# A change to a kernel

A Trainium2 kernel in Tile. Each change is traced through the code before it is run; then its result is given, and at the end why.

## The reference

~~~python
import jax, jax.numpy as jnp
from jax import lax
import numpy as np
D_MODEL = 1024
BATCH = 1
SEQ = 2048
DEPTH = 1
CHUNK = 64
Q_BLOCK = 128
N_HEADS = 8
D_LATENT = D_MODEL // 8
V_HEAD_DIM = 64
ATTN_WIDTH = N_HEADS * V_HEAD_DIM
IDX_HEADS = 8
IDX_DIM = 64
TOPK_MAX = 256
POOL_WINDOWS = (2, 4, 8, 16)
N_POOL_GROUPS = 4
POOL_WIDTH = D_MODEL // 2
POOL_GROUP = POOL_WIDTH // N_POOL_GROUPS
ROPE_THETA = 500000.0
ROPE_FRACTION = 4
D_FF = 11 * D_MODEL // 4
CONV_WIDTH = 3
LN_EPS = 1e-5
ALPHA = (2.0 * DEPTH) ** 0.25
BETA = (8.0 * DEPTH) ** -0.25
PROJ_SIZES = (N_HEADS * D_LATENT,
              D_LATENT,
              IDX_HEADS * IDX_DIM,
              IDX_HEADS,
              IDX_DIM,
              POOL_WIDTH,
              2 * D_MODEL)
PROJ_WIDTH = sum(PROJ_SIZES)
PROJ_SPLITS = tuple(int(v) for v in np.cumsum(PROJ_SIZES)[:-1])
kernel_name = "hybrid_sparse_pool_convffn_deepnorm"
def layer_norm(x, g, b):
    xf = x.astype(jnp.float32)
    mu = jnp.mean(xf, axis=-1, keepdims=True)
    var = jnp.mean(jnp.square(xf - mu), axis=-1, keepdims=True)
    return ((xf - mu) * lax.rsqrt(var + LN_EPS)).astype(x.dtype) * g + b
def rope_cos_sin(positions, dim):
    half = dim // ROPE_FRACTION // 2
    inv_freq = ROPE_THETA ** (-jnp.arange(half, dtype=jnp.float32) / half)
    ang = positions.astype(jnp.float32)[..., None] * inv_freq
    return jnp.cos(ang), jnp.sin(ang)
def apply_partial_rope(x, cos, sin):
    half = cos.shape[-1]
    r = 2 * half
    if x.ndim == 4:
        cos, sin = cos[:, :, None, :], sin[:, :, None, :]
    cos, sin = cos.astype(x.dtype), sin.astype(x.dtype)
    x1, x2 = x[..., :half], x[..., half:r]
    return jnp.concatenate([x1 * cos - x2 * sin, x2 * cos + x1 * sin, x[..., r:]], axis=-1)
def sparse_indexed_attention(q, k_lat, v_lat, q_idx, w_idx, k_idx):
    B, S, H, DL = q.shape
    topk = min(TOPK_MAX, S // 4)
    n_blocks = S // Q_BLOCK
    key_chunk = jnp.arange(S) // CHUNK
    attn_scale = DL ** -0.5
    idx_scale = IDX_DIM ** -0.5
    head_w_scale = IDX_HEADS ** -0.5
    gather = jax.vmap(lambda table, ids: table[ids])
    def one_block(blk):
        start = blk * Q_BLOCK
        qb = lax.dynamic_slice_in_dim(q, start, Q_BLOCK, axis=1)
        qib = lax.dynamic_slice_in_dim(q_idx, start, Q_BLOCK, axis=1)
        wib = lax.dynamic_slice_in_dim(w_idx, start, Q_BLOCK, axis=1)
        q_chunk = (start + jnp.arange(Q_BLOCK)) // CHUNK
        admissible = key_chunk[None, :] <= q_chunk[:, None]
        rel = jax.nn.relu(jnp.einsum('bqhd,bsd->bqhs', qib, k_idx).astype(jnp.float32) * idx_scale)
        idx_score = jnp.einsum('bqh,bqhs->bqs', wib.astype(jnp.float32) * head_w_scale, rel)
        idx_score = jnp.where(admissible[None], idx_score, -jnp.inf)
        _, sel = lax.top_k(idx_score, topk)
        valid = (sel // CHUNK) <= q_chunk[None, :, None]
        k_sel = gather(k_lat, sel)
        v_sel = gather(v_lat, sel)
        s = jnp.einsum('bqhd,bqkd->bqhk', qb, k_sel).astype(jnp.float32) * attn_scale
        s = jnp.where(valid[:, :, None, :], s, -jnp.inf)
        p = jax.nn.softmax(s, axis=-1).astype(v_sel.dtype)
        return jnp.einsum('bqhk,bqkd->bqhd', p, v_sel)
    out = lax.map(one_block, jnp.arange(n_blocks))
    return jnp.transpose(out, (1, 0, 2, 3, 4)).reshape(B, S, H, DL)
def multiscale_pool(u, w_pool, pool_scale):
    B, S, _ = u.shape
    cs = jnp.cumsum(u.astype(jnp.float32), axis=1)
    t = jnp.arange(S)
    means = []
    for g, w in enumerate(POOL_WINDOWS):
        csg = cs[..., g * POOL_GROUP:(g + 1) * POOL_GROUP]
        lagged = jnp.pad(csg, ((0, 0), (w, 0), (0, 0)))[:, :S]
        count = jnp.minimum(t + 1, w).astype(jnp.float32)[None, :, None]
        means.append((csg - lagged) / count)
    pooled = jnp.concatenate(means, axis=-1).astype(u.dtype) - u
    grouped = pooled.reshape(B, S, N_POOL_GROUPS, POOL_GROUP)
    mixed = jnp.einsum('bsgc,gcd->bsgd', grouped, w_pool).reshape(B, S, POOL_WIDTH)
    return mixed * pool_scale
def conv_ffn(x, conv_w, conv_b, w_up, w_down):
    h = x @ w_up
    h = lax.conv_general_dilated(h, conv_w[:, None, :], window_strides=(1,),
                                 padding=[(CONV_WIDTH - 1, 0)],
                                 dimension_numbers=('NWC', 'WIO', 'NWC'),
                                 feature_group_count=2 * D_FF) + conv_b
    gate, val = jnp.split(h, 2, axis=-1)
    return (jax.nn.silu(gate) * val) @ w_down
def setup_inputs(seed: int = 0) -> dict:
    key = jax.random.key(seed)
    ks = jax.random.split(key, 18)
    def nrm(k, shape, scale):
        return jax.random.normal(k, shape, jnp.float32) * scale
    x = nrm(ks[0], (BATCH, SEQ, D_MODEL), 1.0)
    offsets = jax.random.randint(ks[1], (BATCH, 1), 0, 4096, dtype=jnp.int32)
    positions = (offsets + jnp.arange(SEQ, dtype=jnp.int32)[None, :]).astype(jnp.int32)
    return {
        "x": x,
        "positions": positions,
        "w_in": nrm(ks[2], (DEPTH, D_MODEL, PROJ_WIDTH), D_MODEL ** -0.5),
        "w_uv": nrm(ks[3], (DEPTH, N_HEADS, D_LATENT, V_HEAD_DIM), D_LATENT ** -0.5),
        "w_attn_branch": nrm(ks[4], (DEPTH, ATTN_WIDTH, D_MODEL), ATTN_WIDTH ** -0.5),
        "w_pool": nrm(ks[5], (DEPTH, N_POOL_GROUPS, POOL_GROUP, POOL_GROUP), POOL_GROUP ** -0.5),
        "pool_scale": 1.0 + nrm(ks[6], (DEPTH, POOL_WIDTH), 0.1),
        "w_pool_branch": nrm(ks[7], (DEPTH, POOL_WIDTH, D_MODEL), POOL_WIDTH ** -0.5),
        "w_out": nrm(ks[8], (DEPTH, D_MODEL, D_MODEL), BETA * D_MODEL ** -0.5),
        "ln1_g": 1.0 + nrm(ks[9], (DEPTH, D_MODEL), 0.02),
        "ln1_b": nrm(ks[10], (DEPTH, D_MODEL), 0.02),
        "conv_w": nrm(ks[11], (DEPTH, CONV_WIDTH, 2 * D_FF), CONV_WIDTH ** -0.5),
        "conv_b": nrm(ks[12], (DEPTH, 2 * D_FF), 0.01),
        "w_ffn_up": nrm(ks[13], (DEPTH, D_MODEL, 2 * D_FF), D_MODEL ** -0.5),
        "w_ffn_down": nrm(ks[14], (DEPTH, D_FF, D_MODEL), BETA * D_FF ** -0.5),
        "ln2_g": 1.0 + nrm(ks[15], (DEPTH, D_MODEL), 0.02),
        "ln2_b": nrm(ks[16], (DEPTH, D_MODEL), 0.02),
    }
def reference(x, positions, w_in, w_uv, w_attn_branch, w_pool, pool_scale, w_pool_branch,
              w_out, ln1_g, ln1_b, conv_w, conv_b, w_ffn_up, w_ffn_down, ln2_g, ln2_b):
    B, S, _ = x.shape
    cos_q, sin_q = rope_cos_sin(positions, D_LATENT)
    cos_i, sin_i = rope_cos_sin(positions, IDX_DIM)
    for l in range(DEPTH):
        proj = x @ w_in[l]
        q, c_kv, q_idx, w_idx, k_idx, pool_in, gate_logits = jnp.split(proj, PROJ_SPLITS, axis=-1)
        q = apply_partial_rope(q.reshape(B, S, N_HEADS, D_LATENT), cos_q, sin_q)
        k_lat = apply_partial_rope(c_kv, cos_q, sin_q)
        q_idx = apply_partial_rope(q_idx.reshape(B, S, IDX_HEADS, IDX_DIM), cos_i, sin_i)
        k_idx = apply_partial_rope(k_idx, cos_i, sin_i)
        attn = sparse_indexed_attention(q, k_lat, c_kv, q_idx, w_idx, k_idx)
        attn = jnp.einsum('bshd,hde->bshe', attn, w_uv[l]).reshape(B, S, ATTN_WIDTH)
        branch_a = attn @ w_attn_branch[l]
        branch_b = multiscale_pool(pool_in, w_pool[l], pool_scale[l]) @ w_pool_branch[l]
        gate_a, gate_b = jnp.split(jax.nn.sigmoid(gate_logits), 2, axis=-1)
        mixed = (gate_a * branch_a + gate_b * branch_b) @ w_out[l]
        x = layer_norm(ALPHA * x + mixed, ln1_g[l], ln1_b[l])
        ffn = conv_ffn(x, conv_w[l], conv_b[l], w_ffn_up[l], w_ffn_down[l])
        x = layer_norm(ALPHA * x + ffn, ln2_g[l], ln2_b[l])
    return x
_drawn_inputs = setup_inputs
def setup_inputs(seed=0):
    import zlib
    import numpy as np
    out = dict(_drawn_inputs(seed))
    spreads = {}
    factors = {'ln1_g': 2.723, 'ln1_b': 2.801, 'conv_b': 8.0, 'ln2_g': 2.865, 'ln2_b': 2.858}
    for name, (base, spread) in spreads.items():
        noise = np.random.default_rng([zlib.crc32(name.encode()), seed]).standard_normal(out[name].shape)
        drawn = base * np.exp(spread * noise) if base else spread * noise
        out[name] = __import__('jax').numpy.asarray(drawn.astype(out[name].dtype))
    for name, factor in factors.items():
        out[name] = (out[name] * factor).astype(out[name].dtype)
    return out
~~~

## The kernel

This version passes the check below. Parts that the changes do not touch are left out, as marked.

~~~python
import math
from contextlib import ExitStack
import concourse.bass as bass
import concourse.tile as tile
from concourse import mybir
from concourse.masks import make_identity
from concourse._compat import with_exitstack
F32 = mybir.dt.float32
F32R = mybir.dt.float32r
BF16 = mybir.dt.bfloat16
F16 = mybir.dt.float16
I32 = mybir.dt.int32
AF = mybir.ActivationFunctionType
OP = mybir.AluOpType
PSUM = bass.MemoryType.PSUM
S, D = 2048, 1024
P = 128
NB = S // P
G = 512
NG = S // G
RB = G // P
DC = D // P
H, DL, VD = 8, 128, 64
IH, ID = 8, 64
TOPK = 256
PW = 512
WINDOWS = (2, 4, 8, 16)
HALO = 16
DFF = 2816
NF = DFF // P
EPS = 1e-5
ALPHA = 2.0 ** 0.25
C_Q, C_KV, C_IDX, C_POOL, C_GA, C_GB = 0, 1024, 1024, 1736, 2248, 3272
W_IDX = 712
ROT = 16
FREQS = [500000.0 ** (-i / ROT) for i in range(ROT)]
TWO_PI = (6.28125, 0.0019350051879882812, 3.019813448190689e-07, 1.0253376273028358e-11)
MAGIC = 12582912.0
PI32 = 3.1415925
NEG = -3e38
MASKED = -1e30
ULP = 0.6 * 2.0 ** -23
SCALE = DL ** -0.5
SPLIT = (0, 256, 448, 448, 640, 768, 896, 1024)
LAG = 2
LEAD = 2.5
SLACK = 3.0
NPRE = 2
OFF = (4,)
PB = 0
FW = ()
DG = 2
DQ = 0
MS = 'vector'
FIN = 1
GROUPS = ((0, 1), (2,), (3,))
P1AT = (2, 2)
P1N = 1
NFIRST = 1
FINE = "fine"
PAUSE = "pause"
GRAIN = 1
RATE = 0.75
CAP = 1.5
EARLY = 2
SWITCH = "A--"
NSH = (12, 4)
TAIL = ("DPP", "A--", "APV", "D--", "A--", "D--", "A--", "D--")
SCAN = 1.04
def drain(gen):
    for _ in gen:
        pass
class Clocks:
    def __init__(self):
        self.pe = self.dve = self.act = self.pool = 0.0
        self.work = {"dve": 0.0, "act": 0.0, "pool": 0.0}
    def slowest(self):
        return max(self.dve, self.act)
    def backlog(self):
        return self.slowest() - self.pe
class Paced:
    def __init__(self, engine, which, clocks):
        self._e, self._w, self._c = engine, which, clocks
    def __getattr__(self, name):
        f = getattr(self._e, name)
        if not callable(f) or name == "dma_start":
            return f
        def call(*args, **kw):
# ... lines 89 to 112 left out
    def __init__(self, nc, clocks):
        self.tensor = Paced(nc.tensor, "pe", clocks)
        self.vector = Paced(nc.vector, "dve", clocks)
        self.scalar = Paced(nc.scalar, "act", clocks)
        self.gpsimd = Paced(nc.gpsimd, "pool", clocks)
        self.sync = nc.sync
class Share:
    def __init__(self, gen, steps, of):
        self.gen, self.rate, self.credit, self.done = gen, steps / of, 0.0, False
    def tick(self):
        self.credit += self.rate
        while self.credit > 0 and not self.done:
            self.credit -= 1
            self.step()
    def step(self):
        try:
            next(self.gen)
        except StopIteration:
            self.done = True
    def flush(self):
        while not self.done:
            self.step()
class Weights:
    def __init__(self, k, specs, pool=True, first=False):
        self.k, self.specs, self.pool, self.first = k, specs, pool, first
        self.raw, self.parts, self.off = {}, {}, ()
    def load(self, i):
        if i < len(self.specs) and i not in self.raw:
            tiles = []
            for ap in self.specs[i]:
                t = self.k.raw(list(ap.shape))
                self.k.nc.sync.dma_start(t, ap)
                tiles.append(t)
            self.raw[i] = tiles
    def load_one(self, i, n):
        ap = self.specs[i][n]
        t = self.k.raw(list(ap.shape))
        self.k.nc.sync.dma_start(t, ap)
        return t
    def split(self, i, pool=None):
        pool = self.pool and i not in self.off if pool is None else pool
        if i < len(self.specs) and i not in self.parts:
            self.load(i)
            self.parts[i] = [self.k.split_new(t, pool=pool or self.first and (i, n) != (0, 0))
                             for n, t in enumerate(self.raw[i])]
            self.raw[i] = None
    def get(self, i, ahead=2):
        self.split(i)
        for j in range(1, ahead + 1):
            self.load(i + j)
        self.split(i + 1)
        return self.parts.pop(i)
class Kern:
    def __init__(self, ctx, tc, a, out):
# ... lines 167 to 169 left out
        self.const = ctx.enter_context(tc.tile_pool(name="const", bufs=1))
        self.big = ctx.enter_context(tc.tile_pool(name="big", bufs=42))
        self.mid = ctx.enter_context(tc.tile_pool(name="mid", bufs=8))
        self.sm = ctx.enter_context(tc.tile_pool(name="sm", bufs=4))
        self.p1 = ctx.enter_context(tc.tile_pool(name="p1", bufs=4, space=PSUM))
        self.p2 = ctx.enter_context(tc.tile_pool(name="p2", bufs=2, space=PSUM))
        self.dram = ctx.enter_context(tc.tile_pool(name="dram", bufs=1, space=bass.MemoryType.DRAM))
        self.n = 0
        self.credit = self.seen = 0.0
    def _name(self, s):
        self.n += 1
        return f"{s}{self.n}"
    def T(self, shape, dt=F32):
        return self.big.tile(shape, dt, tag="s4", name=self._name("b"))
    def raw(self, shape):
        return self.T(shape)
    def M(self, shape, dt=F32):
        return self.mid.tile(shape, dt, tag="s2", name=self._name("m"))
    def C(self, shape, dt=F32, name="c"):
        n = self._name(name)
        return self.const.tile(shape, dt, tag=n, name=n)
    def sml(self, shape, dt=F32, tag="t", bufs=None):
        return self.sm.tile(shape, dt, tag=tag, name=self._name(tag), bufs=bufs)
    def PS1(self, shape=(P, 512)):
        return self.p1.tile(list(shape), F32, tag="p1", name=self._name("p1_"))
    def PS2(self, shape=(P, 1024)):
        return self.p2.tile(list(shape), F32, tag="p2", name=self._name("p2_"))
    def DT(self, shape, dt=F32, name="d"):
        n = self._name(name)
        return self.dram.tile(shape, dt, tag=n, name=n)
    def split(self, hi, lo, src, pool=False):
        nc = self.nc
        if pool:
            nc.gpsimd.tensor_scalar(hi, src, 1.0, 1.0, op0=OP.mult, op1=OP.mult)
            nc.gpsimd.tensor_tensor(lo, src, hi.bitcast(F32), op=OP.subtract)
        else:
            nc.scalar.activation(hi, src, AF.Copy)
            nc.vector.tensor_tensor(lo, src, hi.bitcast(F32), op=OP.subtract)
    def split_new(self, src, pool=False):
        hi, lo = self.T(list(src.shape), F32R), self.T(list(src.shape), F32R)
        self.split(hi, lo, src, pool)
        return hi, lo
    def mm3(self, ps, ah, al, bh, bl, first, last):
        mm = self.nc.tensor.matmul
        mm(ps, ah, bh, start=first, stop=False)
        mm(ps, ah, bl, start=False, stop=False)
        mm(ps, al, bh, start=False, stop=last)
    def store(self, dst, src):
        self.stores.append((dst, src))
    def after(self, n, f):
        if n == 0:
            f()
        else:
            self.late.append([n, f])
    def flush(self):
        while self.late:
            self.late.pop(0)[1]()
# ... lines 227 to 249 left out
    def run_to_end(self, gen):
        for step in gen:
            self.turn(step)
    def settle(self):
        for _ in range(2):
            for dst, src in self.older:
                self.nc.sync.dma_start(dst, src)
            self.older, self.stores = self.stores, []
    def tables(self):
        nc = self.nc
        posf = self.M([NB, P])
        nc.vector.tensor_copy(posf, self.posi)
        inv = self.C([P, ROT], name="inv")
        for i, f in enumerate(FREQS):
            nc.gpsimd.memset(inv[:, i:i + 1], f)
        pp = self.PS1()
        nc.tensor.transpose(pp[:, :NB], posf, self.ident[:NB, :NB])
        pos = self.C([P, NB], name="pos")
        nc.vector.tensor_copy(pos, pp[:, :NB])
        self.cos = self.C([P, NB, ROT], name="cos")
        self.sin = self.C([P, NB, ROT], name="sin")
        n = NB * ROT
        ang = self.M([P, NB, ROT])
        nc.vector.tensor_tensor(ang, pos.unsqueeze(2).to_broadcast([P, NB, ROT]),
                                inv[:, None, :].to_broadcast([P, NB, ROT]), op=OP.mult)
        ang = ang.rearrange("p b r -> p (b r)")
        kf = self.M([P, n])
        for s in (2.0 ** 21, 2.0 ** 10, 1.0):
            nc.vector.tensor_scalar(kf, ang, 1.0 / (2 * math.pi * s), MAGIC, op0=OP.mult, op1=OP.add)
            nc.vector.tensor_scalar(kf, kf, MAGIC, None, op0=OP.subtract)
            for c in TWO_PI:
                nc.vector.scalar_tensor_tensor(ang, kf, -c * s, ang, op0=OP.mult, op1=OP.add)
        for tab, shift in ((self.sin, 0.0), (self.cos, math.pi / 2)):
            r = self.M([P, n])
            nc.vector.tensor_scalar(r, ang, shift, None, op0=OP.add)
            nc.vector.tensor_scalar(kf, r, PI32, -2 * math.pi, op0=OP.is_gt, op1=OP.mult)
            nc.vector.tensor_tensor(r, r, kf, op=OP.add)
            nc.vector.tensor_scalar(r, r, PI32, -PI32, op0=OP.min, op1=OP.max)
            nc.scalar.activation(tab.rearrange("p b r -> p (b r)"), r, AF.Sin)
        sc = self.M([4, P])
        nc.sync.dma_start(sc, self.a["pool_scale"].rearrange("o (g p) -> (o g) p", p=P))
        nc.tensor.transpose(pp[:, 16:20], sc, self.ident[:4, :4])
        nc.vector.tensor_copy(self.pscale, pp[:, 16:20])
        wp = self.T([P, 4, P])
        nc.sync.dma_start(wp, self.a["w_pool"][0].rearrange("g c d -> c g d"))
        self.wpool = self.C([P, 2, 4, P], F32R, name="wpool")
        self.split(self.wpool[:, 0], self.wpool[:, 1], wp)
    def setup(self):
        nc = self.nc
        self.ident = self.C([P, P], name="ident")
        make_identity(self.tc.nc, self.ident)
        self.mhalf = self.C([P, 1], name="mhalf")
        nc.gpsimd.memset(self.mhalf, -0.5)
        self.ws = self.C([P, NB, IH], name="ws")
        self.kst = self.C([P, S], F32R, name="kst")
        self.halo = self.C([P, 4, HALO], name="halo")
        nc.gpsimd.memset(self.halo, 0.0)
        self.rcount = self.C([P, HALO], name="rcount")
        for t in range(HALO):
            nc.gpsimd.memset(self.rcount[:, t:t + 1], 1.0 / (t + 1))
        self.pscale = self.C([P, 4], name="pscale")
        self.d_cv = [self.DT([G, DL], name="cv") for _ in range(NG)]
        self.d_xT = [[self.DT([P, 2, 2, G], name="xT") for _ in range(DC // 2)] for _ in range(NG)]
        self.d_qi = [self.DT([P, IH * ID], name="qi") for _ in range(NB)]
        self.d_kT = [self.DT([P, G], name="kT") for _ in range(NG)]
        self.d_q = [self.DT([P, H, G], name="q") for _ in range(NG)]
        self.d_gm = [self.DT([P, DC, 2, G], name="gm") for _ in range(NG)]
        self.d_msk = [self.DT([P, P * (b + 1)], BF16, name="msk") for b in range(NB)]
        self.d_at = [self.DT([P, 4, G], name="at") for _ in range(NG)]
        self.d_x1 = [self.DT([P, D], name="x1") for _ in range(NB)]
        self.I = {}
        w = self.a["w_in"][0]
        def cols(c0, n):
            v = w[:, c0:c0 + n].rearrange("(k p) c -> p k c", p=P)
            return [v[:, 0:4], v[:, 4:8]]
        wpb = self.a["w_pool_branch"][0].rearrange("(k p) c -> p k c", p=P)
        specs = []
        self.wi = Weights(self, [cols(C_IDX, 256), cols(C_IDX + 256, 256), cols(C_IDX + 512, 200)], pool=False,
                          first=True)
        for g in range(NG):
            specs += [cols(C_POOL + 256 * c, 256) for c in range(2)]
            specs += [cols(C_Q + 256 * c, 256) for c in range(4)]
            specs += [cols(C_GA + 256 * j, 256) for j in range(4)]
            for j in range(4):
                specs += [cols(C_GB + 256 * j, 256), [wpb[:, :, 256 * j:256 * j + 256]]]
        self.ab = Weights(self, specs)
        self.nab = len(specs) // NG
    def load_x(self, g, parts=1):
        self.xr[g] = [self.T([P, D]) for _ in range(RB)]
        self.load_x_part(g, 0, D // parts)
    def load_x_part(self, g, c0, c1):
        for rb, t in enumerate(self.xr[g]):
            self.nc.sync.dma_start(t[:, c0:c1], self.a["x"][0, (g * RB + rb) * P:(g * RB + rb + 1) * P, c0:c1])
    def transpose_rows(self, rows, out, banks=2):
        for c in range(DC // 2):
            if banks == 1:
                hi, lo = self.T([P, 2, G], F32R), self.T([P, 2, G], F32R)
                for i in range(2):
                    ps = self.PS1()
                    for rb in range(RB):
                        d0 = (2 * c + i) * P
                        self.nc.tensor.transpose(ps[:, rb * P:(rb + 1) * P], rows[rb][:, d0:d0 + P], self.ident)
                    self.split(hi[:, i], lo[:, i], ps)
                out.append((hi, lo))
# ... lines 354 to 356 left out
            for i in range(2):
                for rb in range(RB):
                    d0 = (2 * c + i) * P
                    self.nc.tensor.transpose(ps[:, i, rb * P:(rb + 1) * P], rows[rb][:, d0:d0 + P], self.ident)
            out.append(self.split_new(ps))
            yield 0.9
    def pre_transpose(self, g, pairs):
        out = []
        gen = self.transpose_rows(self.xr.pop(g), out)
        for _ in range(pairs):
            next(gen)
        self.early = (out, gen, pairs)
    def transpose_ahead(self, g, use):
        if self.early is None:
            self.pre_transpose(g, 1)
        (self.xt, gen, n), self.early = self.early, None
        for c in range(DC // 2):
            if c + 1 >= n:
                next(gen, None)
            use(c)
            for i, t in enumerate(self.xt[c]):
                self.store(self.d_xT[g][c][:, i], t.bitcast(F32))
            yield
    def load_parts(self, g, pairs):
        for c in pairs:
            parts = self.T([P, 2, G], F32R), self.T([P, 2, G], F32R)
            for i, t in enumerate(parts):
                self.nc.sync.dma_start(t.bitcast(F32), self.d_xT[g][c][:, i])
            self.xr.setdefault(g, []).append(parts)
    def proj_t(self, ps, w, c0, pairs=range(DC // 2)):
        for dc in (2 * c + i for c in pairs for i in range(2)):
            xh, xl = self.xt[dc // 2]
            wh, wl = w[dc // 4]
            i, j = dc % 2, dc % 4
            self.mm3(ps, wh[:, j, c0:c0 + P], wl[:, j, c0:c0 + P], xh[:, i], xl[:, i], dc == 0, dc == DC - 1)
            if i and dc + 1 < DC and (dc // 2) % GRAIN == GRAIN - 1:
                yield FINE
    def proj_r(self, ps, w, rb, n, pairs=range(DC // 2)):
        r = slice(rb * P, (rb + 1) * P)
        for dc in (2 * c + i for c in pairs for i in range(2)):
            xh, xl = self.xt[dc // 2]
            wh, wl = w[dc // 4]
            i, j = dc % 2, dc % 4
            self.mm3(ps, xh[:, i, r], xl[:, i, r], wh[:, j, :n], wl[:, j, :n], dc == 0, dc == DC - 1)
            if i and dc + 1 < DC and (dc // 2) % GRAIN == GRAIN - 1:
                yield FINE
# ... lines 403 to 421 left out
    def proj_index(self, g, done):
        nc = self.nc
        rows = [self.T([P, 704]) for _ in range(RB)]
        self.rows[g] = rows
        for c in range(3):
            if g == 0:
                self.wi_parts.append(self.wi.get(c))
            w = self.wi_parts[c]
            n = 256 if c < 2 else 200
            if c == 0:
                accs = [self.PS1() for _ in range(RB)]
                def use(pair):
                    for rb in range(RB):
                        drain(self.proj_r(accs[rb][:, :256], w, rb, 256, [pair]))
                yield from self.transpose_ahead(g, use)
                if g + 1 < NG:
                    self.load_x(g + 1)
                else:
                    self.ab.split(0)
                    self.load_parts(0, range(NFIRST))
            for rb in range(RB):
                if c == 0:
                    ps = accs[rb]
                else:
                    if (c, rb) == P1AT and g + 1 < NG:
                        self.pre_transpose(g + 1, P1N)
                    ps = self.PS1()
                    yield from self.proj_r(ps[:, :n], w, rb, n)
                b = g * RB + rb
                if c < 2:
                    nc.scalar.activation(rows[rb][:, c * 256:(c + 1) * 256], ps[:, :256], AF.Copy)
                else:
                    nc.scalar.activation(rows[rb][:, 512:640], ps[:, :128], AF.Copy)
                    nc.scalar.activation(rows[rb][:, 640:704], ps[:, 136:200], AF.Copy)
                    nc.scalar.activation(self.ws[:, b], ps[:, 128:136], AF.Copy, scale=IH ** -0.5)
                yield 2.6
            if c == 0 and g == 0:
                self.tables()
            if c == 1 and done:
                done()
    def finish_index(self, g):
        nc = self.nc
        rows = self.rows.pop(g)
        krs, kds = self.M([P, RB, DL]), self.M([P, RB, 2, ID])
        for rb in range(RB):
            b = g * RB + rb
            r = rows[rb]
            self.store(self.d_cv[g][rb * P:(rb + 1) * P, :], r[:, :DL])
            kr = krs[:, rb]
            self.rope((kr[:, 0:16], kr[:, 16:32]), (r[:, 0:16], r[:, 16:32]),
                      self.cos[:, b], self.sin[:, b], [P, ROT])
            nc.scalar.activation(kr[:, 32:], r[:, 32:DL], AF.Copy)
            v = r[:, 128:704].rearrange("p (h d) -> p h d", d=ID)
            cb = self.cos[:, b, ::2][:, None, :].to_broadcast([P, 9, 8])
            sb = self.sin[:, b, ::2][:, None, :].to_broadcast([P, 9, 8])
            self.rope((v[:, :, 0:8], v[:, :, 8:16]), (v[:, :, 0:8], v[:, :, 8:16]), cb, sb, [P, 9, 8])
            self.store(self.d_qi[b], r[:, 128:640])
            kd = kds[:, rb]
            nc.vector.tensor_copy(kd, r[:, 640:704][:, None, :].to_broadcast([P, 2, ID]))
        def transposes():
            self.keys(g, krs, kds)
        return transposes
    def keys(self, g, krs, kds):
# ... lines 485 to 487 left out
        for rb in range(RB):
            nc.tensor.transpose(pk[:, rb * P:(rb + 1) * P], krs[:, rb], self.ident)
            nc.tensor.transpose(pi[:, rb * P:(rb + 1) * P], kds[:, rb].rearrange("p a d -> p (a d)"), self.ident)
        kT = self.M([P, G])
        nc.scalar.activation(kT, pk, AF.Copy)
# ... lines 493 to 522 left out
    def store_q(self):
        g, c, rows = self.qpend.pop(0)
        for i in range(2):
            ps = self.PS1()
            for rb in range(RB):
                self.nc.tensor.transpose(ps[:, rb * P:(rb + 1) * P], rows[:, rb, i * DL:(i + 1) * DL], self.ident)
            t = self.M([P, G])
            self.nc.scalar.activation(t, ps, AF.Copy)
            self.nc.scalar.dma_start(self.d_q[g][:, 2 * c + i], t)
# ... lines 532 to 560 left out
        def first():
            nc.gpsimd.tensor_copy(self.halo[:, k], u[:, G:])
            add()
        def add():
            cur, s = st["cur"], st["s"]
            nxt = self.T([P, HALO + G])
            lo = HALO - (win - 2 * s)
            nc.gpsimd.tensor_tensor(nxt[:, lo:], cur[:, lo:], cur[:, lo - s:HALO + G - s], op=OP.add)
            st["cur"], st["s"] = nxt, 2 * s
        def last():
            add() if k else first()
            self.fins.append([FIN, less])
        def less():
            cur = st["cur"]
            p = self.M([P, G])
            nc.vector.scalar_tensor_tensor(p, cur[:, HALO:], 1.0 / win, u[:, HALO:], op0=OP.mult, op1=OP.subtract)
            if g == 0:
                t = self.sml([P, HALO], tag="head")
                nc.gpsimd.tensor_tensor(t[:, :win], cur[:, HALO:HALO + win], self.rcount[:, :win], op=OP.mult)
                nc.gpsimd.tensor_tensor(p[:, :win], t[:, :win], u[:, HALO:HALO + win], op=OP.subtract)
            t = self.T([P, 2, G], F32R)
            self.split(t[:, 0], t[:, 1], p)
            self.pooled.append(t)
        return [first] * (k > 0) + [add] * (k - 1) + [last]
    def lazy_step(self):
        for f in self.fins:
            f[0] -= 1
        if self.fins and self.fins[0][0] <= 0:
            self.fins.pop(0)[1]()
        if self.lazy:
            self.lazy.pop(0)()
# ... lines 592 to 604 left out
    def proj_gates(self, g):
# ... lines 606 to 618 left out
                def gate(dst=self.d_gm[g][:, 2 * j + i, 0], ps=ps):
                    ga = self.M([P, G])
                    nc.scalar.activation(ga, ps, AF.Sigmoid)
                    nc.scalar.dma_start(dst, ga)
                self.after(DG, gate)
                yield 5.2
        for j in range(4):
# ... lines 626 to 636 left out
            for i in range(2):
                ps = self.PS1()
                yield from self.proj_t(ps, w, i * P)
                def gate(ps=ps):
                    gb = self.M([P, G])
                    nc.scalar.activation(gb, ps, AF.Sigmoid)
                    gates.append(gb)
                self.after(DG, gate)
                yield 5.2
            if j == 3 and g + 1 < NG:
                self.load_parts(g + 1, range(NPRE, DC // 2))
            if j == 3 and g + 1 == NG:
                self.scores_to(1)
            (wh, wl), = self.ab.get(base + 5 + 2 * j)
            for i in range(2):
# ... lines 652 to 659 left out
                nc.vector.tensor_tensor(gates[i], ps, gates[i], op=OP.mult)
                self.store(self.d_gm[g][:, 2 * j + i, 1], gates[i])
                if j == 3 and g + 1 == NG:
                    self.scores_to(2 * i + 2)
                yield 2.6
    def index_scores(self, g):
# ... lines 666 to 668 left out
        def load(b):
            rows[b] = self.M([P, IH * ID])
            nc.sync.dma_start(rows[b], self.d_qi[b])
        def double(b):
            qd = doubled[b] = self.T([P, IH, 2, ID])
            nc.vector.tensor_copy(qd, rows.pop(b).rearrange("p (h d) -> p h d", d=ID)[:, :, None, :]
                                  .to_broadcast([P, IH, 2, ID]))
        def prepare(b):
            qd = doubled.pop(b)
            ps = self.PS2([P, IH, P])
            for h in range(IH):
                nc.tensor.transpose(ps[:, h], qd[:, h].rearrange("p a d -> p (a d)"), self.ident)
            parts[b] = self.split_new(ps)
        load(blocks[0])
        yield PAUSE
        double(blocks[0])
        yield PAUSE
        prepare(blocks[0])
        yield PAUSE
        for b in blocks:
            N = P * (b + 1)
            more = b + 1 in blocks
            if more:
                load(b + 1)
            qh, ql = parts.pop(b)
            if N <= 1024:
                spans = [(0, N)]
            else:
                spans = [(0, N - SPLIT[b // 2]), (N - SPLIT[b // 2], N)]
            tiles = [self.T([P, hi - lo]) for lo, hi in spans]
            self.I[b] = tiles
            for h in range(IH):
                if h == 3 and more:
                    double(b + 1)
                if h == 5 and more:
                    prepare(b + 1)
                wsc = self.ws[:, b, h:h + 1]
                for t, (lo, hi) in enumerate(spans):
                    nch = 1 if hi - lo <= 512 else 2
                    cw = (hi - lo) // nch
                    ps = self.PS2([P, 2, 512])
                    for c in range(nch):
                        ks = slice(lo + c * cw, lo + c * cw + cw)
                        nc.tensor.matmul(ps[:, c, :cw], qh[:, h], self.kst[:, ks], start=True, stop=False)
                        nc.tensor.matmul(ps[:, c, :cw], ql[:, h], self.kst[:, ks], start=False, stop=True)
                    rl = self.T([P, nch, cw])
                    nc.scalar.activation(rl, ps[:, :nch, :cw], AF.Relu, scale=ID ** -0.5)
# ... lines 716 to 723 left out
    def select(self, halves):
# ... lines 725 to 731 left out
        F = []
# ... lines 733 to 777 left out
        for _ in pend:
            pass
        for k, half in enumerate(halves):
# ... lines 781 to 801 left out
            for i, b in enumerate(half):
                N = P * (b + 1)
# ... lines 804 to 837 left out
    def attn_setup(self):
        v0, k0, v1, k1, w = self.vkw
        (a, b), (c, d) = self.split_new(k0), self.split_new(v0)
        self.uvh, self.uvl = self.split_new(w, pool=True)
        (e, f), (g, h) = self.split_new(k1, pool=True), self.split_new(v1, pool=True)
        self.kh, self.kl, self.vh, self.vl = [a, e], [b, f], [c, g], [d, h]
# ... lines 844 to 859 left out
    def split_q(self, b):
        q, m = self.qraw.pop(b)
        self.qs[b] = self.split_new(q, pool=b > 0) + (m,)
    def scores(self, b, hf):
# ... lines 864 to 874 left out
        N = P * (b + 1)
# ... lines 876 to 909 left out
    def values(self, b, hf):
        nc = self.nc
        st = self.unit.pop((b, hf))
        acc = []
        def av(kb, pt):
# ... lines 915 to 918 left out
            if kb == b:
                i = b % 2
                if i == 0:
                    self.pair[hf] = (self.T([P, 4, 2, P], F32R), self.T([P, 4, 2, P], F32R), [])
                oh, ol, rs = self.pair[hf]
                rs.append(st["r"])
                o = self.T([P, 4, P])
                nc.scalar.activation(o.rearrange("p h q -> p (h q)"), acc[0], AF.Copy)
                self.split(oh[:, :, i], ol[:, :, i], o, pool=PB <= b < NB - 1)
                if i == 1:
                    r = self.M([P, 2, 4, VD])
                    for n, v in enumerate(rs):
                        nc.gpsimd.tensor_copy(r[:, n], v.unsqueeze(2).to_broadcast([P, 4, VD]))
                    self.tails.append([2, lambda: tail(oh, ol, r)])
        def tail(oh, ol, r):
            u, v = self.PS1([P, 2, 2, P]), self.PS1([P, 2, 2, P])
            for j in range(2):
                for i in range(2):
                    nc.tensor.transpose(v[:, j, i], r[:, i, 2 * j:2 * j + 2].rearrange("p h e -> p (h e)"), self.ident)
            rs = self.M([P, 2, 2, P])
            nc.scalar.activation(rs, v, AF.Copy)
            for j in range(2):
                for i in range(2):
                    h4 = 2 * j + i
                    h = hf * 4 + h4
                    self.mm3(u[:, j], self.uvh[:, h], self.uvl[:, h], oh[:, h4], ol[:, h4], i == 0, i == 1)
            at = self.M([P, 2, 2, P])
            nc.vector.tensor_tensor(at, u, rs, op=OP.mult)
            g, rb = divmod(b - 1, RB)
            self.store(self.d_at[g][:, 2 * hf:2 * hf + 2, rb * P:(rb + 2) * P], at.rearrange("p j i q -> p j (i q)"))
        for kb in range(b + 1):
            ps = self.PS1([P, 4, P])
            for h4 in range(4):
                p = st["p"][h4][kb // 8]
                nc.tensor.transpose(ps[:, h4], p[:, (kb % 8) * P:(kb % 8 + 1) * P], self.ident)
            pt = self.T([P, 2, 512], F32R)
            self.split(pt[:, 0], pt[:, 1], ps.rearrange("p h q -> p (h q)"))
            self.avq.append(lambda kb=kb, pt=pt: av(kb, pt))
            self.advance(LAG)
            yield 1.1
    def advance(self, lag):
        for t in self.tails:
            t[0] -= 1
        while self.tails and self.tails[0][0] <= 0:
            self.tails.pop(0)[1]()
        while len(self.avq) > lag:
            self.avq.pop(0)()
    def attention_start(self):
        units = [(b, hf) for b in range(NB) for hf in range(2)]
        self.units = units
        self.ends = [0]
        for b, _ in units:
            self.ends.append(self.ends[-1] + b + 1)
        self.spos, self.sdone = 0.0, False
        def chain():
            for b, hf in units:
                for part in self.scores(b, hf):
                    yield part * (b + 1)
        self.schain = chain()
    def ahead(self, tpos):
        t = tpos + LEAD
        u = 0
        while u < len(self.units) and self.ends[u + 1] <= t:
            u += 1
        if u + 1 >= len(self.units):
            target = self.ends[-1] + 1
        else:
            part = (t - self.ends[u]) / (self.ends[u + 1] - self.ends[u])
            target = self.ends[u + 1] + part * (self.ends[u + 2] - self.ends[u + 1])
        self.scores_to(target)
    def scores_to(self, target):
        while not self.sdone and self.spos < target - 1e-6:
            step = next(self.schain, None)
            if step is None:
                self.sdone = True
            else:
                self.spos += step
    def attention(self):
        tpos = 0
        for u, (b, hf) in enumerate(self.units):
            self.ahead(tpos)
            self.scores_to(self.ends[u + 1])
            if u + 1 == len(self.units):
                self.wab = [self.mix_load("w_attn_branch", k, True) for k in range(4)]
            for _ in self.values(b, hf):
                tpos += 1
                self.ahead(tpos)
                yield
        for _ in range(3):
            self.advance(0)
    def load_norm(self, g, b):
        t = []
        for n in (g, b):
            v = self.T([P, D])
            self.nc.sync.dma_start(v, self.a[n].partition_broadcast(P).rearrange("p o d -> p (o d)"))
            t.append(v)
        return t
    def moments(self, y):
        nc = self.nc
        st = self.sml([P, 2, nc.vector.BN_STATS_DIM], tag="bn")
        for i in range(2):
            nc.vector.bn_stats(st[:, i], y[:, i * 512:(i + 1) * 512])
        mv = self.sml([P, nc.vector.BN_AGGR_DIM], tag="mv")
        nc.vector.bn_aggr(mv, st)
        return mv
    def layer_norm(self, y, gb):
        nc = self.nc
        mv = self.moments(y)
        v, r, t = (self.sml([P, 1], tag=x) for x in ("lv", "lr", "lt"))
        nc.gpsimd.tensor_scalar(v, mv[:, 1:2], EPS, None, op0=OP.add)
        self.rsqrt(r, t, v)
        nc.vector.scalar_tensor_tensor(y, y, mv[:, 0:1], gb[0], op0=OP.subtract, op1=OP.mult)
        nc.vector.scalar_tensor_tensor(y, y, r, gb[1], op0=OP.mult, op1=OP.add)
    def rsqrt(self, r, t, v):
        nc = self.nc
        nc.gpsimd.tensor_tensor(r, v, self.mhalf, op=OP.pow)
        nc.gpsimd.tensor_tensor(t, r, r, op=OP.mult)
        nc.gpsimd.tensor_tensor(t, t, v, op=OP.mult)
        nc.gpsimd.tensor_scalar(t, t, -0.5, 1.5, op0=OP.mult, op1=OP.add)
        nc.gpsimd.tensor_tensor(r, r, t, op=OP.mult)
    def mix_load(self, w, k, pool):
        t = self.T([P, D])
        self.nc.sync.dma_start(t, self.a[w][0, k * P:(k + 1) * P, :])
        return self.split_new(t, pool=pool)
    def mix_out(self):
        nc = self.nc
        def load_at(g):
            t = [self.T([P, 2, G]) for _ in range(2)]
            for i in range(2):
                nc.sync.dma_start(t[i], self.d_at[g][:, 2 * i:2 * i + 2])
            return t
        gms = []
        def load_gm(n):
            if n < NG * DC:
                gm = self.T([P, 2, G])
                nc.sync.dma_start(gm, self.d_gm[n // DC][:, n % DC])
                gms.append(gm)
# ... lines 1056 to 1135 left out
    def x1_rows(self, hf, q, rbs=range(RB)):
        t = []
        for rb in rbs:
            r = self.T([P, D])
            self.nc.sync.dma_start(r, self.d_x1[hf * 8 + q * RB + rb])
            t.append(r)
        return t
# ... lines 1143 to 1176 left out
    def ffn(self):
# ... lines 1178 to 1197 left out
        def hidden(ab, hh, hlow, lo=0, hi=1024, engine=nc.gpsimd):
            c = slice(lo, hi)
            engine.tensor_tensor(ab[0][:, c], ab[0][:, c], ab[1][:, c], op=OP.mult)
            nc.scalar.activation(hh[:, c], ab[0][:, c], AF.Copy)
            engine.tensor_tensor(hlow[:, c], ab[0][:, c], hh[:, c].bitcast(F32), op=OP.subtract)
        def project(ps, w, q):
            wh, wl = w
            for dc in range(DC):
                xh, xl = xts[q][dc // 2]
                self.mm3(ps[:, q], wh[:, dc], wl[:, dc], xh[:, dc % 2], xl[:, dc % 2], dc == 0, dc == DC - 1)
# ... lines 1208 to 1224 left out
        def norm_tick():
            for gen in list(norming):
                if next(gen, "end") == "end":
                    norming.remove(gen)
        def norm(acc, hf, gb, rb):
            where = {"P": nc.gpsimd, "V": nc.vector, "-": None}
            act, gain, shift = (where.get(x, x == "A") for x in (TAIL[rb] if hf else SWITCH))
            b = hf * 8 + rb
            norming.append(self.norm_stages(acc[rb], gb, act, gain, shift, self.out[0, b * P:(b + 1) * P, :]))
            norm_tick()
        def load_acc(acc, hf):
            t = self.T([P, D])
            nc.sync.dma_start(t, self.d_x1[hf * 8 + len(acc)])
            acc.append(t)
        def norms(acc):
            gb = self.load_norm("ln2_g", "ln2_b")
            for rb in range(8):
                norm(acc, 0, gb, rb)
                yield
            while norming:
                norm_tick()
                yield
        old, acc = None, []
        for hf in range(2):
            pend = []
            for f in range(NF):
# ... lines 1251 to 1302 left out
                if f == NF - 1 and hf == 0:
                    ahead = []
                    def transposed():
                        for r in (rows, None):
                            ahead.append([])
                            yield from self.transpose_rows(r or self.x1_rows(1, 1), ahead[-1])
                    tr = Share(transposed(), 8, 8)
                    tr.step()
                    tr.step()
                    for n, _ in enumerate(down(pend, acc)):
                        if n < 3 or n > 4:
                            tr.step()
                        yield
# ... lines 1316 to 1318 left out
                elif f == NF - 1:
                    gb = self.load_norm("ln2_g", "ln2_b")
                    for _ in down(pend, acc, done=lambda rb: norm(acc, 1, gb, rb)):
                        yield
                    while norming:
                        norm_tick()
                elif f and (hf == 0 or f > 2) and (hf == 0 or f < NF - 2):
                    drain(down(pend[:-1], acc, hf == 0 and f == 1))
                    pend = pend[-1:]
                yield
    def scores_and_selection(self, groups):
        for g in groups:
            yield from self.index_scores(g)
        blocks = [b for g in groups for b in range(g * RB, (g + 1) * RB) if b >= 2]
        h = len(blocks) // 2 if len(blocks) < 4 else 2
        yield from self.select([blocks[:h], blocks[h:]])
    def run(self):
        self.qpend, self.rows, self.wi_parts, self.keyed, self.selected = [], {}, [], -1, 1
        self.early, self.xr = None, {}
        self.qraw, self.qs, self.unit, self.avq, self.tails = {}, {}, {}, [], []
        self.pair = {}
        self.load_x(0, 2)
        self.posi = self.M([NB, P], I32)
        self.nc.sync.dma_start(self.posi, self.a["positions"].rearrange("o (b p) -> (o b) p", p=P))
        self.setup()
        self.wi.raw[0] = [self.wi.load_one(0, 0)]
        self.load_x_part(0, D // 2, D)
        self.wi.raw[0].append(self.wi.load_one(0, 1))
        self.pre_transpose(0, 2)
        self.wi.split(0)
        for groups in GROUPS:
            self.bg.append((lambda g=groups[-1]: self.keyed >= g, self.scores_and_selection(groups)))
        done = None
        for g in range(NG):
            self.run_to_end(self.proj_index(g, done))
            done = self.finish_index(g)
        self.load_parts(0, range(NFIRST, DC // 2))
        for g in range(NG):
            for i, step in enumerate(self.proj_pool(g)):
                if i == 1 and g == 0:
                    done()
                    self.wi_parts = None
                self.turn(step)
            self.run_to_end(self.proj_q(g))
            self.run_to_end(self.proj_gates(g))
# ... lines 1364 to 1370 left out
def hybrid_block(ctx, tc, a, out):
    Kern(ctx, tc, a, out).run()
_INS = ["x", "positions", "w_in", "w_uv", "w_attn_branch", "w_pool", "pool_scale", "w_pool_branch", "w_out",
        "ln1_g", "ln1_b", "conv_w", "conv_b", "w_ffn_up", "w_ffn_down", "ln2_g", "ln2_b"]
def kernel(**inputs):
    import numpy as np
    import concourse.bacc as bacc
    from concourse.bass_utils import run_bass_kernel_spmd
    nc = bacc.Bacc("TRN2", target_bir_lowering=False, num_devices=1)
    arrays, a = {}, {}
    for name in _INS:
        v = np.ascontiguousarray(inputs[name])
        arrays[f"in_{name}_dram"] = v
        a[name] = nc.dram_tensor(f"in_{name}_dram", v.shape, mybir.dt.from_np(v.dtype), kind="ExternalInput").ap()
    out = nc.dram_tensor("out_0_dram", (1, S, D), F32, kind="ExternalOutput").ap()
# ... lines 1386 to 1390 left out
~~~

## The check

Each version is built for the chip and then run in the instruction-level simulator with its race detector on. The run must end, and the outputs must be finite and agree with the reference within bounds. A version can fail by a data race, a semaphore race, a deadlock, NaN or inf, wrong values, a read of memory that it has not written, or a refusal by the build. The simulator fills memory that was never written with NaN and refuses most reads of bytes that still belong to an earlier tile. Tile gives a tile its slot at its first write; tiles of one tag take their slots in the order in which the code first writes them, while other ready work may be reordered; a deadlock over slots is found when the kernel is built.

## Change 1, to the kernel above

~~~diff
--- before.py
+++ after.py
@@ -42,10 +42,13 @@
 ULP = 0.6 * 2.0 ** -23
 SCALE = DL ** -0.5
 SPLIT = (0, 256, 448, 448, 640, 768, 896, 1024)
-LAG = 2
+LAG = 3
 LEAD = 2.5
 SLACK = 3.0
 NPRE = 2
+XAT = 0
+SPC, SPN, SPG = 0, 1, 0
+TLAG = 3
 OFF = (4,)
 PB = 0
 FW = ()
@@ -65,7 +68,7 @@
 EARLY = 2
 SWITCH = "A--"
 NSH = (12, 4)
-TAIL = ("DPP", "A--", "APV", "D--", "A--", "D--", "A--", "D--")
+TAIL = ("DPP", "A--", "APV", "D--", "A--", "A--", "A--", "A--")
 SCAN = 1.04
 def drain(gen):
     for _ in gen:
@@ -286,9 +289,7 @@
             nc.vector.tensor_tensor(r, r, kf, op=OP.add)
             nc.vector.tensor_scalar(r, r, PI32, -PI32, op0=OP.min, op1=OP.max)
             nc.scalar.activation(tab.rearrange("p b r -> p (b r)"), r, AF.Sin)
-        sc = self.M([4, P])
-        nc.sync.dma_start(sc, self.a["pool_scale"].rearrange("o (g p) -> (o g) p", p=P))
-        nc.tensor.transpose(pp[:, 16:20], sc, self.ident[:4, :4])
+        nc.tensor.transpose(pp[:, 16:20], self.psc, self.ident[:4, :4])
         nc.vector.tensor_copy(self.pscale, pp[:, 16:20])
         wp = self.T([P, 4, P])
         nc.sync.dma_start(wp, self.a["w_pool"][0].rearrange("g c d -> c g d"))
@@ -375,7 +376,7 @@
                 next(gen, None)
             use(c)
             for i, t in enumerate(self.xt[c]):
-                self.store(self.d_xT[g][c][:, i], t.bitcast(F32))
+                self.spill.append((self.d_xT[g][c][:, i], t.bitcast(F32)))
             yield
     def load_parts(self, g, pairs):
         for c in pairs:
@@ -433,10 +434,13 @@
                 def use(pair):
                     for rb in range(RB):
                         drain(self.proj_r(accs[rb][:, :256], w, rb, 256, [pair]))
-                yield from self.transpose_ahead(g, use)
-                if g + 1 < NG:
-                    self.load_x(g + 1)
-                else:
+                n = 0
+                for _ in self.transpose_ahead(g, use):
+                    if n == (XAT if g else 3) and g + 1 < NG:
+                        self.load_x(g + 1)
+                    n += 1
+                    yield
+                if g + 1 == NG:
                     self.ab.split(0)
                     self.load_parts(0, range(NFIRST))
             for rb in range(RB):
@@ -454,6 +458,10 @@
                     nc.scalar.activation(rows[rb][:, 512:640], ps[:, :128], AF.Copy)
                     nc.scalar.activation(rows[rb][:, 640:704], ps[:, 136:200], AF.Copy)
                     nc.scalar.activation(self.ws[:, b], ps[:, 128:136], AF.Copy, scale=IH ** -0.5)
+                if c >= SPC and (g or c >= SPG):
+                    for _ in range(SPN):
+                        if self.spill:
+                            self.store(*self.spill.pop(0))
                 yield 2.6
             if c == 0 and g == 0:
                 self.tables()
@@ -929,7 +937,7 @@
                     r = self.M([P, 2, 4, VD])
                     for n, v in enumerate(rs):
                         nc.gpsimd.tensor_copy(r[:, n], v.unsqueeze(2).to_broadcast([P, 4, VD]))
-                    self.tails.append([2, lambda: tail(oh, ol, r)])
+                    self.tails.append([TLAG, lambda: tail(oh, ol, r)])
         def tail(oh, ol, r):
             u, v = self.PS1([P, 2, 2, P]), self.PS1([P, 2, 2, P])
             for j in range(2):
@@ -1336,10 +1344,12 @@
         self.qpend, self.rows, self.wi_parts, self.keyed, self.selected = [], {}, [], -1, 1
         self.early, self.xr = None, {}
         self.qraw, self.qs, self.unit, self.avq, self.tails = {}, {}, {}, [], []
-        self.pair = {}
+        self.pair, self.spill = {}, []
         self.load_x(0, 2)
         self.posi = self.M([NB, P], I32)
         self.nc.sync.dma_start(self.posi, self.a["positions"].rearrange("o (b p) -> (o b) p", p=P))
+        self.psc = self.M([4, P])
+        self.nc.sync.dma_start(self.psc, self.a["pool_scale"].rearrange("o (g p) -> (o g) p", p=P))
         self.setup()
         self.wi.raw[0] = [self.wi.load_one(0, 0)]
         self.load_x_part(0, D // 2, D)
@@ -1351,6 +1361,8 @@
         done = None
         for g in range(NG):
             self.run_to_end(self.proj_index(g, done))
+            while self.spill:
+                self.store(*self.spill.pop(0))
             done = self.finish_index(g)
         self.load_parts(0, range(NFIRST, DC // 2))
         for g in range(NG):
~~~

### Trace

1. The hunks in order.
   - Constants: `LAG` 2→3. New `XAT`, `SPC/SPN/SPG` and `TLAG = 3`. Two `TAIL` entries become "A--".
   - `tables`: the `sc` tile (tag s2) is replaced by `self.psc`, loaded in `run`.
   - `transpose_ahead`: appends to `self.spill` instead of calling `self.store` (d_xT, tag s4 sources).
   - `proj_index`: `load_x(g+1)` moves inside the transpose loop (4 s4 tiles). One spill entry is released per row block.
   - `values`: the tail counter starts at `TLAG` instead of 2.
   - `run`: creates `self.spill`, loads `psc`, and flushes the spill after each `proj_index`.

2. `TAIL` is unpacked by `where.get(x, x == "A") for x in ...`. "A--" gives True, None, None, a triple already present in the tuple. There are still eight entries for rb 0..7. The body of `norm_stages` is partly left out, but this argument triple is already used by `SWITCH` and other `TAIL` entries. No new operand arises.

3. Is `self.psc` written before its transpose? `run` allocates it and issues `self.nc.sync.dma_start(self.psc, ...)` before `self.setup()`. `tables` runs in `proj_index(0)` after c == 0, when `self.ident` also exists. The s2 tiles up to that transpose are posi, psc, posf, ang, kf, r and r: seven against `bufs=8`, even with none released. This closes on both the writer and the slots.

4. Spill count. Each `transpose_ahead` appends 4 pairs × 2 tiles = 8 entries. `if c >= SPC and (g or c >= SPG)` is true for all c, so 12 row-block steps release up to 12 entries: four in c = 0, four in c = 1, and c = 2 finds the list empty. The `while self.spill` loop in `run` covers any rest. The xt tiles are read by `proj_r` until c = 2 rb = 3 in any case, so their stores do not obviously lengthen their lives. `turn`, which issues the stores, is left out.

5. Could a d_xT read precede its write? The first reader is `load_parts(0, range(NFIRST))` at g = 3, c = 0. d_xT[0] entered `stores` during g = 0, three groups earlier. d_xT[3] is released in c = 0 and c = 1 of g = 3. Its reader is `load_parts(g + 1, ...)` in the gates of a later loop. The order of the code is kept.

6. Early `load_x`. At g = 1 or 2, n = 0, the body runs after `use(0)`, with pairs 0 and 1 transposed. Visible s4 tiles are 12 index weight parts, 4 old x rows, 4 xt tiles, 4 new x rows and perhaps 4 earlier `rows`: 28. The remaining xt and the new `rows` raise this to 36 at most, under 42. The first background group waits for `keyed >= 1`, and `done()` is called only after c == 1 of g = 2. At g = 0 the load comes at n = 3, after all transposes. `self.xr[g]` was popped by `pre_transpose`, and the new entry has key g+1. No circular wait on slots follows from the visible lines.

7. `LAG = 3`. After each `self.advance(LAG)` at most three `pt` tiles remain queued, and four exist just before it: one more s4 slot than earlier. The other attention tiles are partly hidden in `scores` and `attn_load`, so their total cannot be formed. PSUM: queued `av` calls are first in, first out, so one accumulator is open at a time. A tail adds `u` and `v`, making three of four p1 slots while it runs; the next transpose tile makes four. That fits.

8. Does the longer tail count survive a change of unit? For b = 1, hf = 0, the unit has two kb trips, so its last `av` runs in the next unit's advances. The lambda holds that call's own `oh`, `ol`, `r`, and `tail` holds the b and hf of its own `values` call. Replacing `self.pair[hf]` later does not alter them. In mid run, say b = 7, a tail is appended at 3 and three later advances fire it; the next unit supplies at least eight. Good there.

9. The end has no next unit. What happens to the last tail? The last unit is b = 15, hf = 1, with kb 0..15. After kb = 15 appends its `av`, `advance(3)` pops until three entries remain: kb 13, 14, 15. `attention` then does `for _ in range(3): self.advance(0)`.
   - First call: existing tails are decremented, then the queue is emptied. kb = 15 equals b and i = 1, so `[3, tail]` is appended after the decrement.
   - Second call: 3→2, not `<= 0`.
   - Third call: 2→1, not `<= 0`.

   The generator ends with the tail still in `self.tails`. With the earlier start of 2, the same calls gave 1, then 0, and fired it. `LAG` does not alter this, because `advance(0)` empties the queue whatever is left.

10. Could anything else fire it? The printed callers of `advance` are `values` and `attention` only; `values` has no unit left. Lines 1364 to 1370 of `run` and part of `mix_out` are left out, and no printed line there empties `tails`. The hf = 0 tail of b = 15 does fire, within the sixteen advances of the last unit.

11. What is lost? For b = 15, `divmod(14, 4)` gives g = 3, rb = 2. The missing store is `self.d_at[3][:, 2:4, 256:512]`. No other tail writes those DRAM bytes: hf = 0 writes heads 0:2, and b = 13 writes columns 0:256. `load_at(3)` with i = 1 reads `self.d_at[g][:, 2:4]`, all 512 columns, 256 of them never written. They feed the attention branch of the last 256 rows.

12. Weighing. The spill, the early loads and `psc` close on counts; one extra attention slot stays unproved but is small. The lost last tail is certain on every schedule, since it is a count in the tracing code. The forecast is a read of DRAM that was never written, in `load_at(3)`, met ahead of the NaN it would carry into the output.

Verdict before the run: it reads memory that it has not written, or goes out of bounds (chance of passing: 4 in 100).

### Result

The version produced NaN or inf.

~~~text
NonfiniteError: at81_183 has 65536 nan elements, 50%
~~~

## Trying a fix

Steps 9 to 11 found this. By the order of names, `at81` is `self.d_at[3]`; the 65536 NaN are 128·2·256, half of the `[P, 2, G]` read in `load_at(3)`. The repair must supply `TLAG + 1` closing calls of `advance(0)`, which keeps `TLAG = 3`.

~~~diff
--- before.py
+++ after.py
@@ -1013,5 +1013,5 @@
                 self.ahead(tpos)
                 yield
-        for _ in range(3):
+        for _ in range(TLAG + 1):
             self.advance(0)
     def load_norm(self, g, b):
~~~

The first closing call appends the last tail at 3 and the next three bring it to 2, 1 and 0, so it fires and queues its store before `attention` ends, where it also ended before. The added call finds `avq` empty and takes no new tile beyond those of the tail. The left-out end of `run` likely settles the stores as it did. What stays open is a race that the NaN concealed. Chance of passing: 90 in 100.

The patched version passed the check.

The run confirms that one more closing call is enough and that nothing hidden behind the NaN fails in the simulator; the patched version was not run on a chip. The patch cures the fault, since the missing store is now traced. It adds no ordering and gives up no part of the change. The hunks of the change were run only together, so the pass does not judge any of them alone. That the left-out end of `run` settles the stores was a guess, and the pass fits it.

## Why change 1 failed

A counter of n, set in a call after that call's decrement, needs n further calls before it reaches zero. The rule comes from the order inside `advance`: tails are decremented first, and the last `av` then appends. Before the change the counter started at 2, so three closing calls were exactly enough, with none to spare.

A chip would be harmed too: the same instructions are absent, so heads 4 to 7 of the last 256 rows would come from whatever the DRAM held (not run).

The trace in hindsight. Step 9 decided it, and steps 10 and 11 found the tile and columns. Step 8 is false in "so its last `av` runs in the next unit's advances": with `LAG = 3`, the b = 1, hf = 0 entry needs three later appends, two in (1, 1) and the third in (2, 0), so it runs in (2, 0). The finding is untouched. Step 11 is loose in "hf = 0 writes heads 0:2": the slice 0:2 of `d_at` counts pairs of heads, so hf = 0 writes heads 0 to 3, and the missing slice 2:4 holds heads 4 to 7. Step 12's "met ahead of the NaN it would carry" differs in form from the message, which reports NaN elements in the `at` tensor. Step 10 rested partly on left-out lines of `run` and `mix_out`; the result settles that nothing there emptied `tails` in time. Step 7's unformed slot total stopped neither the build nor the patched version.

To carry over. When a countdown for deferred work is lengthened, replay the final flush by hand from the last item appended, including whether the decrement comes before the append, and count whether the fixed number of flush calls brings it to zero.
